# Normalised block of windowed attention and gated convolution with residual

A Trainium2 kernel in raw Bass for eight cores, and a series of changes to it. Each change is traced through the code, then its result is given.

Each core normalises 1280 rows of `x_ext`, transposes them into `hT`, and runs every projection as 32 accumulating matmuls per PSUM bank with weights streamed through a four-slot ring. Attention is a generator whose steps are emitted between the matmuls of the next head's projections. The gated convolution and the two sigmoid merges follow, with intermediates spilled to DRAM scratch. The last phase computes eight output tiles of 128 tokens: `evac` multiplies PSUM by `gpost` into `oA` or `oB`, and `finish` normalises each tile, adds four quarters of `x` held in `xr` or in `oA[2]` and `oA[3]`, and stores them. Every order between queues comes from tickets, a semaphore with a count, which `_waits` turns into waits and drops when that queue has already waited for as much.

## The inputs

The reference program's inputs, by name, type and shape, before any split over the cores:

~~~text
x: float32 [1, 8192, 4096]
norm_pre: float32 [1, 4096]
w_in: float32 [1, 4096, 34816]
b_merge: float32 [1, 8192]
attn_sink: float32 [1, 32]
conv_w: float32 [1, 3, 4096]
conv_b: float32 [1, 4096]
w_attn_out: float32 [1, 4096, 4096]
w_conv_out: float32 [1, 4096, 4096]
w_out: float32 [1, 4096, 4096]
norm_post: float32 [1, 4096]
~~~

## The kernel

This version passes the check below.

~~~python
import numpy as np
import ml_dtypes
from contextlib import ExitStack
import concourse.bass as bass
import concourse.mybir as mybir
from concourse.bass_utils import run_bass_kernel_spmd
F32 = mybir.dt.float32
BF16 = mybir.dt.bfloat16
AF = mybir.ActivationFunctionType
ALU = mybir.AluOpType
AX = mybir.AxisListType
D = 4096
S = 8192
NCORES = 8
TOK = S // NCORES
EXT = TOK + 256
KC = D // 128
HD = 128
NQH = 32
NKVH = 8
EPS = 1e-6
SCALE = HD ** -0.5
NSLOT = 4
T_Q = 0
T_K = 32
T_V = 40
T_AG = 48
T_CB = 80
T_CC = 112
T_CX = 144
T_CG = 176
T_MA = 208
T_MB = 240
N_IN = 272
SB_CONST = 16512
SB_RING = SB_CONST + 6144
SB_X = SB_RING + NSLOT * 8192
SB_R = SB_X + KC * EXT * 2
SB_R2 = SB_R + KC * TOK * 2
SB_END = 229344
ENGS = ("pe", "act", "dve", "pool", "sp")
COMPUTE = ("pe", "act", "dve")
class Sem:
    def __init__(self, h):
        self.h = h
        self.count = 0
class Ctx:
    def __init__(self, nc, es):
        self.nc = nc
        self.es = es
        self.esem = {e: Sem(es.enter_context(nc.semaphore("sq_" + e))) for e in COMPUTE}
        self.waited = {e: {} for e in ENGS}
        self.ops = {e: [] for e in ENGS}
    def new_sem(self, name):
        return Sem(self.es.enter_context(self.nc.semaphore(name)))
    def _waits(self, eng, waits):
        best = {}
        for t in waits:
            if t is not None and best.get(t[0], 0) < t[1]:
                best[t[0]] = t[1]
        out = []
        for s, v in best.items():
            if self.waited[eng].get(s, 0) < v:
                self.waited[eng][s] = v
                out.append((s.h, v))
        return out
    def op(self, eng, fn, waits=(), signal=True):
        w = self._waits(eng, waits)
        inc = None
        ticket = None
        if signal:
            s = self.esem[eng]
            s.count += 1
            inc = (s.h, 1)
            ticket = (s, s.count)
        self.ops[eng].append((fn, w, inc))
        return ticket
    def dma(self, eng, out, in_, dsem, waits=()):
        w = self._waits(eng, waits)
        dsem.count += 16
        self.ops[eng].append((lambda e: e.dma_start(out=out, in_=in_), w, (dsem.h, 16)))
        return (dsem, dsem.count)
    def wait_only(self, eng, waits):
        w = self._waits(eng, waits)
        if w:
            self.ops[eng].append((None, w, None))
    def done(self, *engs):
        return [(self.esem[e], self.esem[e].count) for e in engs if self.esem[e].count]
    def run(self):
        ops = self.ops
        def replay(e, lst):
            for fn, w, inc in lst:
                for (h, v) in w:
                    e.wait_ge(h, v)
                if fn is None:
                    continue
                ins = fn(e)
                if inc is not None:
                    ins.then_inc(inc[0], inc[1])
        with self.nc.Block() as block:
            @block.tensor
            def _(e):
                replay(e, ops["pe"])
            @block.scalar
            def _(e):
                replay(e, ops["act"])
            @block.vector
            def _(e):
                replay(e, ops["dve"])
            @block.gpsimd
            def _(e):
                replay(e, ops["pool"])
            @block.sync
            def _(e):
                replay(e, ops["sp"])
class Ring:
    def __init__(self, cx, slots):
        self.cx = cx
        self.slots = slots
        self.lds = {e: [cx.new_sem("wld_%s%d" % (e, i)) for i in range(len(slots))] for e in ("pool", "sp")}
        self.free = [None] * len(slots)
        self.n = 0
    def load(self, src, eng="pool", waits=()):
        i = self.n % len(self.slots)
        self.n += 1
        t = self.cx.dma(eng, self.slots[i][:], src, self.lds[eng][i], waits=[self.free[i]] + list(waits))
        return i, t
def fl(*ts):
    o = []
    for t in ts:
        if isinstance(t, list):
            o.extend(fl(*t))
        elif t is not None:
            o.append(t)
    return o
def build_nc():
    nc = bass.Bass("TRN2", target_bir_lowering=False)
    din = lambda name, shape, dt=F32: nc.dram_tensor(name, shape, dt, kind="ExternalInput").ap()
    x_ext = din("x_ext", [EXT, D])
    w_in = din("w_in", [N_IN, 128, D])
    w_a = din("w_a", [KC, 128, D])
    w_b = din("w_b", [KC, 128, D])
    w_o = din("w_o", [KC, 128, D])
    bm_d = din("bm", [128, 64])
    sink_d = din("sinkb", [128, NQH])
    convw_d = din("convw", [128, 3 * KC])
    convb_d = din("convb", [128, KC])
    gpost_d = din("gpost", [128, D])
    gprebc_d = din("gprebc", [128, D])
    identb_d = din("identb", [128, 128], BF16)
    onesb_d = din("onesb", [128, 128], BF16)
    masks_d = din("masks", [128, 4 * 128], BF16)
    rm_d = din("rmat", [128, 128])
    cos_d = din("cosT", [32, EXT])
    sin_d = din("sinT", [32, EXT])
    out_d = nc.dram_tensor("out", [TOK, D], F32, kind="ExternalOutput").ap()
    dscr = lambda name, shape, dt: nc.dram_tensor(name, shape, dt, kind="Internal").ap()
    ag_sp = dscr("ag_sp", [KC, 128, TOK], BF16)
    ma_sp = dscr("ma_sp", [KC, 128, TOK], F32)
    gb_sp = dscr("gb_sp", [KC, 128, TOK], F32)
    wo_bf = dscr("wo_bf", [KC, 128, D], BF16)
    with ExitStack() as es:
        cx = Ctx(nc, es)
        at = lambda name, shape, dt, off: nc.alloc_sbuf_tensor_at(name, shape, dt, offset=off)
        cur = [SB_CONST]
        def const(name, shape, dt):
            n = shape[1] * (4 if dt == F32 else 2)
            t = at(name, shape, dt, cur[0])
            cur[0] += (n + 31) // 32 * 32
            assert cur[0] <= SB_RING
            return t
        bm = const("bm_s", [128, 64], F32)
        sinkb = const("sink_s", [128, NQH], F32)
        esink = const("esink_s", [128, NQH], F32)
        convw = const("convw_s", [128, 3 * KC], F32)
        convb = const("convb_s", [128, KC], F32)
        identb = const("identb_s", [128, 128], BF16)
        onesb = const("onesb_s", [128, 128], BF16)
        masks = const("masks_s", [128, 512], BF16)
        rmat = const("rmat_s", [128, 128], F32)
        ssq = const("ssq_s", [128, 64], F32)
        rso = const("rso_s", [128, 32], F32)
        st = const("st_s", [128, 40], F32)
        def region(base):
            pos = [base]
            def take(name, shape, dt):
                n = (4 if dt == F32 else 2)
                for s_ in shape[1:]:
                    n *= s_
                t = at(name, shape, dt, pos[0])
                pos[0] += (n + 31) // 32 * 32
                assert pos[0] <= SB_END, name
                return t
            return take
        slots = [at("wr%d" % i, [128, D], BF16, SB_RING + i * 8192) for i in range(NSLOT)]
        ring = Ring(cx, slots)
        banks = [es.enter_context(nc.psum_tensor("bank%d" % i, [128, 512], F32)) for i in range(8)]
        bfree = [[] for _ in range(8)]
        csem = cx.new_sem("const")
        xsem = [cx.new_sem("xld%d" % i) for i in range(2)]
        gsem = cx.new_sem("gprel")
        gsem2 = cx.new_sem("gpostl")
        tsem = cx.new_sem("tabs")
        ksem = cx.new_sem("kswap")
        ldq = [cx.new_sem("ldq%d" % i) for i in range(8)]
        spl = [cx.new_sem("spl%d" % i) for i in range(2)]
        gbs = [cx.new_sem("gbs%d" % i) for i in range(2)]
        mas = [cx.new_sem("mas%d" % i) for i in range(2)]
        wsem = cx.new_sem("wocast")
        osem = [cx.new_sem("ost%d" % i) for i in range(8)]
        xrs = [cx.new_sem("xr%d" % i) for i in range(8)]
        hT = at("hT", [128, KC, EXT], BF16, SB_X)
        OWN2 = [(128, 512), (640, 512)]
        OWNL = [(0, 512), (512, 512)]
        PAIRS = [(0, 1), (2, 3), (4, 5), (6, 7)]
        rhs_h = lambda kc, tok0, n: hT[:, kc, tok0:tok0 + n]
        def proj(src, rhs_fn, chunks, inter=None, every=4, kc_waits=None):
            si, lt = ring.load(src)
            wt = ring.slots[si][:].rearrange("p (k c) -> p k c", c=128)
            ticket = None
            for kc in range(KC):
                for ci, (tok0, n, bi) in enumerate(chunks):
                    waits = []
                    if kc == 0:
                        waits = fl(lt, bfree[bi])
                    if kc_waits is not None and ci == 0 and kc in kc_waits:
                        waits = waits + list(kc_waits[kc])
                    lastm = kc == KC - 1 and ci == len(chunks) - 1
                    fn = (lambda e, o=banks[bi][:, 0:n], l=wt[:, kc, :], r=rhs_fn(kc, tok0, n), s=(kc == 0), p=(kc == KC - 1):
                          e.matmul(o, l, r, start=s, stop=p))
                    ticket = cx.op("pe", fn, waits=waits, signal=lastm)
                if inter is not None and kc % every == every - 1 and kc != KC - 1:
                    next(inter, None)
            ring.free[si] = ticket
            return ticket
        P = region(SB_R)
        xt = [P("xt%d" % i, [128, D], F32) for i in range(2)]
        hnb = [P("hnb%d" % i, [128, D], BF16) for i in range(2)]
        junk = P("junk0", [128, D], BF16)
        gbc = P("gbc", [128, D], F32)
        ct = None
        for (s_t, d_t) in [(bm, bm_d), (sinkb, sink_d), (convw, convw_d), (convb, convb_d), (identb, identb_d),
                           (onesb, onesb_d), (masks, masks_d), (rmat, rm_d)]:
            ct = cx.dma("sp", s_t[:], d_t, csem)
        tgb = cx.dma("sp", gbc[:], gprebc_d, gsem)
        xt_free = [None, None]
        hn_free = [None, None]
        bbf = [banks[i][:].bitcast(BF16) for i in range(8)]
        junk_free = None
        for t in range(10):
            b = t % 2
            lt = cx.dma("sp", xt[b][:], x_ext[t * 128:(t + 1) * 128, :], xsem[b], waits=fl(xt_free[b]))
            t_sq = cx.op("act", lambda e, b=b, t=t: e.activation(junk[:], xt[b][:], AF.Square, accum_out=st[:, t:t + 1]),
                         waits=fl(lt, junk_free))
            junk_free = t_sq
            t1 = cx.op("dve", lambda e, t=t: e.tensor_scalar(st[:, 10 + t:11 + t], st[:, t:t + 1], 1.0 / D, EPS,
                                                              ALU.mult, ALU.add), waits=[t_sq])
            t2 = cx.op("act", lambda e, t=t: e.activation(st[:, 20 + t:21 + t], st[:, 10 + t:11 + t], AF.Sqrt),
                       waits=[t1])
            t3 = cx.op("dve", lambda e, t=t: e.reciprocal(st[:, 30 + t:31 + t], st[:, 20 + t:21 + t]), waits=[t2])
            t4 = cx.op("dve", lambda e, b=b, t=t: e.scalar_tensor_tensor(
                hnb[b][:], xt[b][:], st[:, 30 + t:31 + t], gbc[:], ALU.mult, ALU.mult),
                waits=fl(t3, lt, tgb, hn_free[b]))
            xt_free[b] = [t4, t_sq]
            tp = None
            for g in range(4):
                bi = b * 4 + g
                for i in range(8):
                    kc = g * 8 + i
                    tp = cx.op("pe", lambda e, bi=bi, i=i, b=b, kc=kc: e.transpose(
                        bbf[bi][:, i * 128:(i + 1) * 128], hnb[b][:, kc * 128:(kc + 1) * 128], identb[:]),
                        waits=fl(t4, ct, bfree[bi]) if i == 0 else (), signal=(i == 7))
                src = bbf[bi][:, :].rearrange("p (k d) -> p k d", d=128)
                dst = hT[:, g * 8:(g + 1) * 8, t * 128:(t + 1) * 128]
                if g % 2 == 0:
                    ev = cx.op("act", lambda e, src=src, dst=dst: e.activation(dst, src, AF.Copy), waits=[tp])
                else:
                    ev = cx.op("dve", lambda e, src=src, dst=dst: e.tensor_copy(dst, src), waits=[tp])
                bfree[bi] = [ev]
            hn_free[b] = tp
        cx.wait_only("pe", fl(bfree))
        P = region(SB_R)
        kT = P("kT", [128, NKVH, EXT], BF16)
        vtok = P("vtok", [128, 10, 1024], BF16)
        cosT = P("cosT_s", [32, EXT], F32)
        sinS = P("sinS_s", [32, EXT], F32)
        att_base = SB_R + 2 * 20480 + 2 * EXT * 4
        P = region(att_base)
        k32 = P("k32", [32, EXT], F32)
        ksw = P("ksw", [32, EXT], F32)
        kt1 = P("kt1", [32, EXT], F32)
        kt2 = P("kt2", [32, EXT], F32)
        vT_sb = [P("vTsb%d" % i, [128, EXT], BF16) for i in range(2)]
        fence = cx.done("pe", "act", "dve")
        tc1 = cx.dma("sp", cosT[:], cos_d, tsem, waits=fence)
        tc2 = cx.dma("sp", sinS[:], sin_d, tsem, waits=fence)
        cx.wait_only("act", cx.done("dve"))
        cx.wait_only("dve", cx.done("act"))
        sets = [(0, 1, 2), (3, 4, 5)]
        CH3 = [(0, 512), (512, 512), (1024, 256)]
        pending = None
        k_post = None
        vsb_free = [None, None]
        for ti in range(16):
            isk = ti < 8
            g = ti % 8
            bs = sets[ti % 2]
            tk = proj(w_in[(T_K if isk else T_V) + g], rhs_h, [(tok0, n, bs[i]) for i, (tok0, n) in enumerate(CH3)])
            if pending is not None:
                pending()
                pending = None
            if isk:
                for i, (tok0, n) in enumerate(CH3):
                    ea = cx.op("act", lambda e, g=g, i=i, tok0=tok0, n=n, bs=bs: e.activation(
                        kT[:, g, tok0:tok0 + n], banks[bs[i]][:, 0:n], AF.Copy), waits=[tk])
                    ed = cx.op("act", lambda e, i=i, tok0=tok0, n=n, bs=bs: e.activation(
                        k32[0:32, tok0:tok0 + n], banks[bs[i]][0:32, 0:n], AF.Copy), waits=fl(tk, k_post))
                    bfree[bs[i]] = [ed]
                d1 = cx.dma("sp", ksw[0:16, :], k32[16:32, :], ksem, waits=fl(ed, k_post))
                d2 = cx.dma("sp", ksw[16:32, :], k32[0:16, :], ksem, waits=fl(ed, k_post))
                o1 = cx.op("dve", lambda e: e.tensor_tensor(kt1[:], k32[:], cosT[:], ALU.mult),
                           waits=fl(ed, tc1, tc2, k_post))
                o2 = cx.op("dve", lambda e: e.tensor_tensor(kt2[:], ksw[:], sinS[:], ALU.mult),
                           waits=fl(d1, d2, tc2, k_post))
                k_post = cx.op("dve", lambda e, g=g: e.tensor_tensor(kT[0:32, g, :], kt1[:], kt2[:], ALU.add),
                               waits=[o1, o2, ea])
            else:
                vb = ti % 2
                for i, (tok0, n) in enumerate(CH3):
                    ea = cx.op("act", lambda e, vb=vb, i=i, tok0=tok0, n=n, bs=bs: e.activation(
                        vT_sb[vb][:, tok0:tok0 + n], banks[bs[i]][:, 0:n], AF.Copy), waits=fl(tk, vsb_free[vb]))
                    bfree[bs[i]] = [ea]
                def post(g=g, vb=vb, ea=ea):
                    for t in range(10):
                        bi = 6 + t // 5
                        tpt = cx.op("pe", lambda e, bi=bi, t=t, vb=vb: e.transpose(
                            bbf[bi][:, (t % 5) * 128:(t % 5 + 1) * 128], vT_sb[vb][:, t * 128:(t + 1) * 128], identb[:]),
                            waits=fl(ea, bfree[bi]) if t % 5 == 0 else (), signal=(t % 5 == 4))
                        if t % 5 == 4:
                            c1 = cx.op("dve", lambda e, g=g, bi=bi, t=t: e.tensor_copy(
                                vtok[:, t - 4:t + 1, g * 128:(g + 1) * 128],
                                bbf[bi][:, 0:640].rearrange("p (t d) -> p t d", d=128)), waits=[tpt])
                            bfree[bi] = [c1]
                    vsb_free[vb] = tpt
                pending = post
        pending()
        P = region(att_base)
        qT = [P("qT%d" % i, [128, TOK], BF16) for i in range(2)]
        q32 = P("q32", [128, TOK], F32)
        qsw = P("qsw", [32, TOK], F32)
        sg = [P("sg%d" % i, [128, TOK], F32) for i in range(2)]
        pT = [P("pT%d" % i, [128, 384], BF16) for i in range(3)]
        sgt = P("sgt", [128, TOK], F32)
        rden = P("rden", [128, 512], F32)
        agf = P("agf", [128, 512], F32)
        agout = [P("agout%d" % i, [128, TOK], BF16) for i in range(2)]
        cx.wait_only("act", cx.done("dve", "pe"))
        cx.wait_only("dve", cx.done("act", "pe"))
        t_es = cx.op("act", lambda e: e.activation(esink[:], sinkb[:], AF.Exp), waits=[ct])
        A = (0, 1)
        B = (2, 3)
        A_free = fl(bfree[0], bfree[1])
        B_free = fl(bfree[2], bfree[3])
        q_ready = [None, None]
        q_free = [None, None]
        sg_ready = [None, None]
        sg_free = [None, None]
        sgt_free = None
        rot_free = None
        s_free = [fl(bfree[4]), fl(bfree[5])]
        pT_free = [None, None, None]
        acc_free = fl(bfree[6], bfree[7])
        ag_free = [None, None]
        cnt = {"s": 0, "p": 0}
        ag_spill = []
        rden_free = None
        agf_free = None
        def attention(h):
            nonlocal acc_free, rden_free, agf_free
            g = h // 4
            hb = h % 2
            last_s = None
            for hf in range(2):
                tiles = list(range(4 * hf, 4 * hf + 6))
                info = {}
                def emit_S(t):
                    nonlocal last_s
                    n_lo = max(t - 2, 4 * hf)
                    n_hi = min(t, 4 * hf + 3)
                    N = (n_hi - n_lo + 1) * 128
                    si = cnt["s"] % 2
                    cnt["s"] += 1
                    pi = cnt["p"] % 3
                    cnt["p"] += 1
                    sb_ = banks[4 + si]
                    mlist = []
                    for n in range(n_lo, n_hi + 1):
                        mi = None
                        if n == t:
                            mi = 0 if t == 0 else 1
                        elif n == t - 2:
                            mi = 3 if t == 9 else 2
                        if mi is not None:
                            mlist.append(((n - n_lo) * 128, mi))
                    ts = cx.op("pe", lambda e, sb_=sb_, t=t, n_lo=n_lo, N=N: e.matmul(
                        sb_[:, 0:N], kT[:, g, t * 128:(t + 1) * 128], qT[hb][:, n_lo * 128:n_lo * 128 + N],
                        start=True, stop=True), waits=fl(q_ready[hb], s_free[si]), signal=(len(mlist) == 0))
                    for k_, (off, mi) in enumerate(mlist):
                        lastm = (k_ == len(mlist) - 1)
                        ts = cx.op("pe", lambda e, sb_=sb_, off=off, mi=mi: e.matmul(
                            sb_[:, off:off + 128], identb[:], masks[:, mi * 128:(mi + 1) * 128],
                            start=False, stop=True, skip_group_check=True), signal=lastm)
                    last_s = ts
                    te = cx.op("act", lambda e, sb_=sb_, pi=pi, N=N: e.activation(
                        pT[pi][:, 0:N], sb_[:, 0:N], AF.Exp, scale=SCALE), waits=fl(ts, pT_free[pi], t_es))
                    s_free[si] = [te]
                    info[t] = (pi, n_lo, N, te)
                def emit_PV(t):
                    pi, n_lo, N, te = info[t]
                    c0 = (n_lo - 4 * hf) * 128
                    first = (t == tiles[0])
                    cx.op("pe", lambda e, t=t, pi=pi, c0=c0, N=N, first=first: e.matmul(
                        banks[6][:, c0:c0 + N], vtok[:, t, g * 128:(g + 1) * 128], pT[pi][:, 0:N],
                        start=first, stop=True, skip_group_check=True),
                        waits=fl(te, acc_free if first else None), signal=False)
                    td = cx.op("pe", lambda e, pi=pi, c0=c0, N=N, first=first: e.matmul(
                        banks[7][:, c0:c0 + N], onesb[:], pT[pi][:, 0:N],
                        start=first, stop=True, skip_group_check=True), signal=True)
                    pT_free[pi] = td
                    return td
                emit_S(tiles[0])
                yield
                td = None
                for i, t in enumerate(tiles):
                    if i + 1 < len(tiles):
                        emit_S(tiles[i + 1])
                    td = emit_PV(t)
                    yield
                e1 = cx.op("act", lambda e, h=h: e.activation(rden[:], banks[7][:], AF.Ln, bias=esink[:, h:h + 1]),
                           waits=fl(td, t_es, rden_free))
                e2 = cx.op("act", lambda e: e.activation(rden[:], rden[:], AF.Exp, scale=-1.0), waits=[e1])
                e3 = cx.op("dve", lambda e: e.tensor_tensor(agf[:], banks[6][:], rden[:], ALU.mult),
                           waits=fl(e2, td, agf_free))
                e4 = cx.op("dve", lambda e, hf=hf, hb=hb: e.tensor_tensor(
                    agout[hb][:, hf * 512:(hf + 1) * 512], agf[:], sg[hb][:, hf * 512:(hf + 1) * 512],
                    ALU.mult), waits=fl(e3, sg_ready[hb], ag_free[hb]))
                acc_free = [e3, e1]
                rden_free = e3
                agf_free = e4
            q_free[hb] = last_s
            sg_free[hb] = e4
            dsp = cx.dma("sp", ag_sp[h], agout[hb][:], spl[hb], waits=[e4])
            ag_free[hb] = dsp
            ag_spill.append(dsp)
        for h in range(NQH + 1):
            gen = attention(h - 1) if h >= 1 else None
            if h < NQH:
                hb = h % 2
                bfree[0] = bfree[1] = fl(A_free)
                tq = proj(w_in[T_Q + h], rhs_h, [(tok0, n, A[i]) for i, (tok0, n) in enumerate(OWN2)], inter=gen)
                for i in range(2):
                    ea = cx.op("act", lambda e, hb=hb, i=i: e.activation(
                        qT[hb][:, i * 512:(i + 1) * 512], banks[A[i]][:, :], AF.Copy), waits=fl(tq, q_free[hb]))
                    ed = cx.op("act", lambda e, i=i: e.activation(
                        q32[:, i * 512:(i + 1) * 512], banks[A[i]][:, :], AF.Copy), waits=fl(tq, rot_free))
                def rot_hook(hb=hb, ea=ea, ed=ed):
                    nonlocal A_free, rot_free
                    for i in range(2):
                        tr = cx.op("pe", lambda e, i=i: e.matmul(
                            banks[A[i]][:, :], rmat[:], q32[:, i * 512:(i + 1) * 512], start=True, stop=True),
                            waits=fl(ea, ed, ct), signal=(i == 1))
                    for i in range(2):
                        ev = cx.op("act", lambda e, i=i: e.activation(
                            qsw[:, i * 512:(i + 1) * 512], banks[A[i]][0:32, :], AF.Copy), waits=fl(tr, rot_free))
                    o1 = cx.op("dve", lambda e: e.tensor_tensor(q32[0:32, :], q32[0:32, :], cosT[:, 128:128 + TOK],
                                                                ALU.mult), waits=fl(tr, ed, rot_free))
                    o2 = cx.op("dve", lambda e: e.tensor_tensor(qsw[:], qsw[:], sinS[:, 128:128 + TOK], ALU.mult),
                               waits=fl(ev, rot_free))
                    o3 = cx.op("dve", lambda e, hb=hb: e.tensor_tensor(qT[hb][0:32, :], q32[0:32, :], qsw[:], ALU.add),
                               waits=fl(o1, o2, ea, q_free[hb]))
                    rot_free = o3
                    A_free = [ea, ed, ev]
                    q_ready[hb] = [o3, ea]
                A_free = [ea, ed]
                q_ready[hb] = None
                def g_inter(gen=gen, hook=rot_hook):
                    step = 0
                    fin = gen is None
                    while True:
                        if step == 1:
                            hook()
                        if not fin:
                            try:
                                next(gen)
                            except StopIteration:
                                fin = True
                        step += 1
                        yield
                bfree[2] = bfree[3] = fl(B_free)
                tg = proj(w_in[T_AG + h], rhs_h, [(tok0, n, B[i]) for i, (tok0, n) in enumerate(OWN2)],
                          inter=g_inter())
                for i in range(2):
                    a1 = cx.op("act", lambda e, i=i: e.activation(
                        sgt[:, i * 512:(i + 1) * 512], banks[B[i]][:, :], AF.Exp, scale=-1.0), waits=fl(tg, sgt_free))
                    a2 = cx.op("act", lambda e, i=i: e.activation(
                        sgt[:, i * 512:(i + 1) * 512], sgt[:, i * 512:(i + 1) * 512], AF.Ln, bias=1.0), waits=[a1])
                    ea = cx.op("act", lambda e, i=i: e.activation(
                        sgt[:, i * 512:(i + 1) * 512], sgt[:, i * 512:(i + 1) * 512], AF.Exp, scale=-1.0), waits=[a2])
                    eb = cx.op("dve", lambda e, hb=hb, i=i: e.tensor_tensor(
                        sg[hb][:, i * 512:(i + 1) * 512], banks[B[i]][:, :], sgt[:, i * 512:(i + 1) * 512],
                        ALU.mult), waits=fl(ea, sg_free[hb]))
                sgt_free = eb
                B_free = [ea, eb]
                sg_ready[hb] = eb
            if gen is not None:
                for _ in gen:
                    pass
        bfree[0] = bfree[1] = fl(A_free)
        bfree[2] = bfree[3] = fl(B_free)
        bfree[4], bfree[5] = s_free
        bfree[6] = bfree[7] = fl(acc_free)
        np_ = [0]
        def pair():
            p = PAIRS[np_[0] % 4]
            np_[0] += 1
            return p
        P = region(SB_R)
        agT = P("agT", [128, KC, TOK], BF16)
        gA = [P("gA%d" % i, [128, TOK], F32) for i in range(2)]
        mst = [P("mst%d" % i, [128, TOK], F32) for i in range(2)]
        fence = cx.done("pe", "act", "dve") + ag_spill[-2:]
        cx.wait_only("act", fence)
        cx.wait_only("dve", fence)
        lds = []
        for q in range(8):
            lds.append(cx.dma("sp", agT[:, q * 4:(q + 1) * 4, :], ag_sp[q * 4:(q + 1) * 4].rearrange("j p t -> p j t"),
                              ldq[q], waits=fence))
        rhs_ag = lambda kc, tok0, n: agT[:, kc, tok0:tok0 + n]
        gA_ready = [None, None]
        gA_free = [None, None]
        mst_free = [None, None]
        ma_spill = []
        def emit_LA(j):
            pb = pair()
            tL = proj(w_in[T_MA + j], rhs_h, [(tok0, n, pb[i]) for i, (tok0, n) in enumerate(OWN2)])
            for i in range(2):
                ea = cx.op("act", lambda e, i=i, j=j, pb=pb: e.activation(
                    gA[j % 2][:, i * 512:(i + 1) * 512], banks[pb[i]][:, :], AF.Sigmoid, bias=bm[:, j:j + 1]),
                    waits=fl(tL, gA_free[j % 2]))
                bfree[pb[i]] = [ea]
            gA_ready[j % 2] = ea
        def emit_YA(j):
            pa = pair()
            tY = proj(w_a[j], rhs_ag, [(tok0, n, pa[i]) for i, (tok0, n) in enumerate(OWNL)],
                      kc_waits=({q * 4: [lds[q]] for q in range(8)} if j == 0 else None))
            for i in range(2):
                vm = cx.op("dve", lambda e, i=i, j=j, pa=pa: e.tensor_tensor(
                    mst[j % 2][:, i * 512:(i + 1) * 512], banks[pa[i]][:, :], gA[j % 2][:, i * 512:(i + 1) * 512],
                    ALU.mult), waits=fl(tY, gA_ready[j % 2], mst_free[j % 2]))
                bfree[pa[i]] = [vm]
            gA_free[j % 2] = vm
            dsp = cx.dma("sp", ma_sp[j], mst[j % 2][:], spl[j % 2], waits=[vm])
            mst_free[j % 2] = dsp
            ma_spill.append(dsp)
        emit_LA(0)
        emit_LA(1)
        for j in range(KC):
            emit_YA(j)
            if j + 2 < KC:
                emit_LA(j + 2)
        cbT = at("cbT", [128, KC, TOK], BF16, SB_R)
        P = region(SB_R2)
        Csb = P("Csb", [128, 1026], F32)
        u = P("u", [128, 1026], F32)
        c0t = P("c0t", [128, TOK], F32)
        c2t = P("c2t", [128, TOK], F32)
        tB = P("tB", [128, TOK], F32)
        sgc = P("sgc", [128, TOK], F32)
        fence = cx.done("act", "dve") + ma_spill[-2:]
        cx.wait_only("act", fence)
        cx.wait_only("dve", fence)
        PA = (0, 1, 2)
        PB = (3, 4, 5)
        CH342 = [(127, 342), (469, 342), (811, 342)]
        u_free = None
        c2_free = None
        tB_free = None
        wo_cast = None
        for c in range(KC):
            tC = proj(w_in[T_CC + c], rhs_h, [(tok0, n, PA[i]) for i, (tok0, n) in enumerate(CH342)])
            for i in range(3):
                ea = cx.op("act", lambda e, i=i: e.activation(Csb[:, i * 342:(i + 1) * 342], banks[PA[i]][:, 0:342],
                                                               AF.Copy), waits=fl(tC, u_free))
                bfree[PA[i]] = [ea]
            tX = proj(w_in[T_CX + c], rhs_h, [(tok0, n, PB[i]) for i, (tok0, n) in enumerate(CH342)])
            for i in range(3):
                ed = cx.op("dve", lambda e, i=i: e.tensor_tensor(u[:, i * 342:(i + 1) * 342],
                                                                 Csb[:, i * 342:(i + 1) * 342],
                                                                 banks[PB[i]][:, 0:342], ALU.mult),
                           waits=fl(tX, ea, c2_free))
                bfree[PB[i]] = [ed]
            a0 = cx.op("act", lambda e, c=c: e.activation(c0t[:], u[:, 1:1025], AF.Identity, bias=convb[:, c:c + 1],
                                                          scale=convw[:, KC + c:KC + c + 1]), waits=fl(ed, c2_free))
            v1 = cx.op("dve", lambda e, c=c: e.scalar_tensor_tensor(c0t[:], u[:, 0:1024], convw[:, c:c + 1], c0t[:],
                                                                     ALU.mult, ALU.add), waits=fl(a0, ed))
            v2 = cx.op("dve", lambda e, c=c: e.scalar_tensor_tensor(c2t[:], u[:, 2:1026],
                                                                     convw[:, 2 * KC + c:2 * KC + c + 1], c0t[:],
                                                                     ALU.mult, ALU.add), waits=fl(v1, tB_free))
            u_free = v2
            tBk = proj(w_in[T_CB + c], rhs_h, [(tok0, n, PA[i]) for i, (tok0, n) in enumerate(OWN2)])
            for i in range(2):
                vb = cx.op("dve", lambda e, i=i: e.tensor_tensor(tB[:, i * 512:(i + 1) * 512], banks[PA[i]][:, :],
                                                                 c2t[:, i * 512:(i + 1) * 512], ALU.mult),
                           waits=fl(tBk, v2, tB_free))
                bfree[PA[i]] = [vb]
            c2_free = vb
            tG = proj(w_in[T_CG + c], rhs_h, [(tok0, n, PB[i]) for i, (tok0, n) in enumerate(OWN2)])
            for i in range(2):
                eg = cx.op("act", lambda e, i=i: e.activation(sgc[:, i * 512:(i + 1) * 512], banks[PB[i]][:, :],
                                                               AF.Silu), waits=fl(tG, tB_free))
                bfree[PB[i]] = [eg]
            tB_free = cx.op("dve", lambda e, c=c: e.tensor_tensor(cbT[:, c, :], tB[:], sgc[:], ALU.mult),
                            waits=fl(eg, vb))
            wo_cast = cx.dma("pool", wo_bf[c], w_o[c], wsem)
        cb_done = tB_free
        P = region(SB_R2)
        gst = [P("gst%d" % i, [128, TOK], F32) for i in range(2)]
        gld = [P("gld%d" % i, [128, TOK], F32) for i in range(2)]
        cx.wait_only("act", cx.done("dve"))
        gst_free = [None, None]
        gb_spill = []
        for j in range(KC):
            pb = pair()
            tL = proj(w_in[T_MB + j], rhs_h, [(tok0, n, pb[i]) for i, (tok0, n) in enumerate(OWN2)])
            for i in range(2):
                ea = cx.op("act", lambda e, i=i, j=j, pb=pb: e.activation(
                    gst[j % 2][:, i * 512:(i + 1) * 512], banks[pb[i]][:, :], AF.Sigmoid, bias=bm[:, 32 + j:33 + j]),
                    waits=fl(tL, gst_free[j % 2]))
                bfree[pb[i]] = [ea]
            gst_free[j % 2] = cx.dma("sp", gb_sp[j], gst[j % 2][:], spl[j % 2], waits=[ea])
            gb_spill.append(gst_free[j % 2])
        h_done = tL
        P = region(SB_X)
        mT = [P("mT%d" % i, [128, KC, 512], BF16) for i in range(2)]
        mld = [P("mld%d" % i, [128, TOK], F32) for i in range(2)]
        tYb = P("tYb", [128, TOK], F32)
        rhs_cb = lambda kc, tok0, n: cbT[:, kc, tok0:tok0 + n]
        gld_free = [cb_done, cb_done]
        mld_free = [h_done, h_done]
        tYb_free = None
        m_done = None
        for j in range(KC):
            jb = j % 2
            pa = pair()
            lg = cx.dma("sp", gld[jb][:], gb_sp[j], gbs[jb], waits=fl(gb_spill[j], gld_free[jb]))
            lm = cx.dma("sp", mld[jb][:], ma_sp[j], mas[jb], waits=fl(ma_spill[j], mld_free[jb]))
            tY = proj(w_b[j], rhs_cb, [(tok0, n, pa[i]) for i, (tok0, n) in enumerate(OWNL)],
                      kc_waits={0: [cb_done]} if j == 0 else None)
            for i in range(2):
                vm = cx.op("dve", lambda e, i=i, jb=jb, pa=pa: e.tensor_tensor(
                    tYb[:, i * 512:(i + 1) * 512], banks[pa[i]][:, :], gld[jb][:, i * 512:(i + 1) * 512],
                    ALU.mult), waits=fl(tY, lg, tYb_free))
                bfree[pa[i]] = [vm]
            gld_free[jb] = vm
            for i in range(2):
                m_done = cx.op("dve", lambda e, i=i, j=j, jb=jb: e.tensor_tensor(
                    mT[i][:, j, :], tYb[:, i * 512:(i + 1) * 512], mld[jb][:, i * 512:(i + 1) * 512], ALU.add),
                    waits=fl(vm, lm))
            tYb_free = m_done
            mld_free[jb] = m_done
        P = region(SB_R)
        oA = [P("oA%d" % i, [128, D], F32) for i in range(4)]
        xr = [P("xr%d" % i, [128, 1024], F32) for i in range(6)]
        oB = [at("oB%d" % i, [128, D], F32, SB_X + i * 16384) for i in range(2)]
        gpost = at("gpost_s", [128, D], F32, SB_X + KC * TOK * 2)
        ojunk = at("ojunk", [128, 512], BF16, SB_END - 1056)
        cb_read = cx.done("pe")
        tgp = cx.dma("pool", gpost[:], gpost_d, gsem2, waits=fl(m_done))
        cx.wait_only("sp", [wo_cast])
        o_tile = oA + oB + oA[:2]
        xbuf = {}
        for tt in (0, 1, 2, 3, 6, 7):
            for p in range(4):
                n = len(xbuf)
                xbuf[tt, p] = (xr[n % 6][:], n % 6)
        for tt in (4, 5):
            for p in range(4):
                xbuf[tt, p] = (oA[tt - 2][:, p * 1024:(p + 1) * 1024], 6 + (tt - 4))
        xb_free = [fl(gld_free, gb_spill[-2:])] * 6
        xload = {}
        junk_t = None
        store_done = [None] * 8
        stores = []
        last_mm = [None] * 8
        ev = {}
        def load_x(tt, p):
            buf, bi = xbuf[tt, p]
            xload[tt, p] = cx.dma("pool", buf, x_ext[(tt + 1) * 128:(tt + 2) * 128, p * 1024:(p + 1) * 1024], xrs[bi],
                                  waits=fl(xb_free[bi]))
        def load_w(c):
            return [ring.load(wo_bf[c * 4 + q], eng="sp") for q in range(4)]
        def mm(half, base, sl, t, kc):
            si, lt = sl[kc // 8]
            wt = ring.slots[si][:].rearrange("p (k n) -> p k n", n=512)
            waits = [lt] if kc % 8 == 0 else []
            if kc == 0:
                waits = waits + fl(bfree[base + t], m_done)
            fn = (lambda e, o=banks[base + t][:, :], l=mT[half][:, kc, t * 128:(t + 1) * 128], r=wt[:, kc % 8, :],
                  s=(kc == 0), p=(kc == KC - 1): e.matmul(o, l, r, start=s, stop=p))
            freed = kc % 8 == 7 and t == 3
            tk = cx.op("pe", fn, waits=waits, signal=(freed or kc == KC - 1))
            if freed:
                ring.free[si] = tk
            if kc == KC - 1:
                last_mm[half * 4 + t] = tk
        def evac(base, tt, c):
            nonlocal junk_t
            b = base + tt % 4
            sq = cx.op("act", lambda e, b=b, tt=tt, c=c: e.activation(
                ojunk[:], banks[b][:], AF.Square, accum_out=ssq[:, tt * 8 + c:tt * 8 + c + 1]),
                waits=fl(last_mm[tt], junk_t))
            junk_t = sq
            w = []
            if c == 0:
                if tt < 4:
                    w = cb_read
                elif tt < 6:
                    w = [last_mm[3]]
                else:
                    w = fl(store_done[tt - 6])
            cp = cx.op("dve", lambda e, b=b, tt=tt, c=c: e.tensor_tensor(
                o_tile[tt][:, c * 512:(c + 1) * 512], banks[b][:], gpost[:, c * 512:(c + 1) * 512], ALU.mult),
                waits=fl(sq, tgp, w))
            bfree[b] = [cp]
            ev[tt] = (sq, cp)
        def finish(tt, eng, after=()):
            sq, cp = ev[tt]
            r1 = cx.op("dve", lambda e, tt=tt: e.reduce_sum(rso[:, tt:tt + 1], ssq[:, tt * 8:tt * 8 + 8], AX.X),
                       waits=[sq])
            r2 = cx.op("dve", lambda e, tt=tt: e.tensor_scalar(rso[:, 8 + tt:9 + tt], rso[:, tt:tt + 1], 1.0 / D,
                                                                EPS, ALU.mult, ALU.add), waits=[r1])
            r3 = cx.op("act", lambda e, tt=tt: e.activation(rso[:, 16 + tt:17 + tt], rso[:, 8 + tt:9 + tt], AF.Sqrt),
                       waits=[r2])
            r4 = cx.op("dve", lambda e, tt=tt: e.reciprocal(rso[:, 24 + tt:25 + tt], rso[:, 16 + tt:17 + tt]),
                       waits=[r3])
            for p in range(4):
                buf, bi = xbuf[tt, p]
                a = p * 1024
                v = cx.op("dve", lambda e, tt=tt, buf=buf, a=a: e.scalar_tensor_tensor(
                    o_tile[tt][:, a:a + 1024], o_tile[tt][:, a:a + 1024], rso[:, 24 + tt:25 + tt], buf,
                    ALU.mult, ALU.add), waits=fl(r4, xload[tt, p], cp))
                if bi < 6:
                    xb_free[bi] = [v]
                sd = cx.dma(eng, out_d[tt * 128:(tt + 1) * 128, a:a + 1024], o_tile[tt][:, a:a + 1024], osem[tt],
                            waits=[v])
                if p < len(after):
                    load_x(*after[p])
            store_done[tt] = sd
            stores.append(sd)
        for half in range(2):
            for c in range(8):
                base = 4 * (np_[0] % 2)
                np_[0] += 1
                sl = load_w(c)
                if half == 0 and c == 6:
                    for p in range(6):
                        load_x(p // 4, p % 4)
                if half == 1 and c == 7:
                    for t in range(4):
                        for kc in range(KC):
                            mm(half, base, sl, t, kc)
                        evac(base, 4 + t, c)
                        finish(4 + t, "sp", [(7, 2), (7, 3)] if t == 2 else ())
                    continue
                for kc in range(KC):
                    for t in range(4):
                        mm(half, base, sl, t, kc)
                for t in range(4):
                    evac(base, half * 4 + t, c)
                if half == 0 and c == 7:
                    finish(0, "pool", [(1, 2), (1, 3), (2, 0), (2, 1)])
                    finish(1, "pool", [(2, 2), (2, 3), (3, 0), (3, 1)])
                if half == 1 and c == 0:
                    finish(2, "pool", [(3, 2), (3, 3), (6, 0), (6, 1)])
                if half == 1 and c == 1:
                    finish(3, "pool", [(6, 2), (6, 3), (7, 0), (7, 1)])
                if half == 1 and c == 2:
                    for tt in (4, 5):
                        lx = cx.dma("pool", oA[tt - 2][:], x_ext[(tt + 1) * 128:(tt + 2) * 128, :], xrs[2 + tt],
                                    waits=fl(store_done[tt - 2]))
                        for p in range(4):
                            xload[tt, p] = lx
        cx.wait_only("sp", stores)
        cx.wait_only("pool", stores)
        cx.run()
        return nc
def _tiles(w, n):
    r, c = w.shape
    return np.ascontiguousarray(w.reshape(r // 128, 128, c // n, n).transpose(2, 1, 0, 3)).reshape(c // n, 128, r // 128 * n)
def _host_prep(x, norm_pre, w_in, b_merge, attn_sink, conv_w, conv_b, w_attn_out, w_conv_out, w_out, norm_post):
    f32 = np.float32
    x2 = np.asarray(x, f32).reshape(S, D)
    w_in2 = _tiles(np.asarray(w_in, f32).reshape(D, -1), 128)
    w_a2 = _tiles(np.asarray(w_attn_out, f32).reshape(D, D), 128)
    w_b2 = _tiles(np.asarray(w_conv_out, f32).reshape(D, D), 128)
    w_o2 = np.ascontiguousarray(np.asarray(w_out, f32).reshape(4, 8, 128, 8, 512).transpose(3, 0, 2, 1, 4)).reshape(KC, 128, D)
    bm = np.ascontiguousarray(np.asarray(b_merge, f32).reshape(64, 128).T)
    sinkb = np.ascontiguousarray(np.broadcast_to(np.asarray(attn_sink, f32).reshape(1, NQH), (128, NQH)))
    cw = np.asarray(conv_w, f32).reshape(3, KC, 128)
    convw = np.ascontiguousarray(cw.transpose(2, 0, 1).reshape(128, 3 * KC))
    convb = np.ascontiguousarray(np.asarray(conv_b, f32).reshape(KC, 128).T)
    gpost = np.ascontiguousarray(np.broadcast_to(np.asarray(norm_post, f32).reshape(1, D), (128, D)))
    gprebc = np.ascontiguousarray(np.broadcast_to(np.asarray(norm_pre, f32).reshape(1, D), (128, D)))
    identb = np.eye(128, dtype=f32).astype(ml_dtypes.bfloat16)
    onesb = np.ones((128, 128), dtype=f32).astype(ml_dtypes.bfloat16)
    jj = np.arange(128)[:, None]
    ii = np.arange(128)[None, :]
    NEG = np.float32(-30000.0)
    mL = np.where(jj >= ii, np.float32(0.0), NEG).astype(f32)
    mR = np.where(jj <= ii, np.float32(0.0), NEG).astype(f32)
    full = np.full((128, 128), NEG, f32)
    rmat = np.zeros((128, 128), f32)
    for p in range(16):
        rmat[p + 16, p] = 1.0
        rmat[p, p + 16] = 1.0
    rot = 32
    inv_freq = (np.float32(500000.0) ** (-np.arange(0, rot, 2, dtype=f32) / np.float32(rot))).astype(f32)
    xpad = np.zeros((S + 256, D), f32)
    xpad[128:128 + S] = x2
    in_maps = []
    for c in range(NCORES):
        pos = (np.arange(EXT, dtype=np.int64) + c * TOK - 128)
        posf = np.clip(pos, 0, S - 1).astype(f32)
        ang = (posf[:, None] * inv_freq[None, :]).astype(f32)
        cosv = np.cos(ang).astype(f32).T
        sinv = np.sin(ang).astype(f32).T
        cosT = np.ascontiguousarray(np.concatenate([cosv, cosv], axis=0))
        sinS = np.ascontiguousarray(np.concatenate([-sinv, sinv], axis=0))
        masks = np.concatenate([full if c == 0 else mL, mL, mR, full if c == NCORES - 1 else mR], axis=1)
        in_maps.append({
            "x_ext": np.ascontiguousarray(xpad[c * TOK:c * TOK + EXT]),
            "w_in": w_in2, "w_a": w_a2, "w_b": w_b2, "w_o": w_o2,
            "bm": bm, "sinkb": sinkb, "convw": convw, "convb": convb, "gpost": gpost, "gprebc": gprebc,
            "identb": identb, "onesb": onesb,
            "masks": np.ascontiguousarray(masks).astype(ml_dtypes.bfloat16),
            "cosT": cosT, "sinT": sinS, "rmat": rmat,
        })
    return in_maps
def kernel(x, norm_pre, w_in, b_merge, attn_sink, conv_w, conv_b, w_attn_out, w_conv_out, w_out, norm_post):
    in_maps = _host_prep(x, norm_pre, w_in, b_merge, attn_sink, conv_w, conv_b, w_attn_out, w_conv_out, w_out,
                         norm_post)
    nc = build_nc()
    res = run_bass_kernel_spmd(nc, in_maps, core_ids=list(range(NCORES)))
    outs = [np.asarray(r["out"], dtype=np.float32) for r in res.results]
    return np.concatenate(outs, axis=0).reshape(1, S, D)
~~~

## The check

Each version is built for the chip and then run in the instruction-level simulator with its race detector on. The run must end, and the outputs must be finite and agree with the reference within bounds. A version can fail by a data race (a PSUM bank conflict among them), a semaphore race, a deadlock, NaN or inf, wrong values, a read of memory that it has not written, or a refusal by the build. The simulator fills memory that was never written with NaN and refuses most reads of bytes that still belong to an earlier tile.

## Change 1, to the kernel above

This one passes the check and is taken as given; a later change starts from it.

~~~diff
--- before.py
+++ after.py
@@ -686,7 +686,7 @@
         for tt in (4, 5):
             for p in range(4):
                 xbuf[tt, p] = (oA[tt - 2][:, p * 1024:(p + 1) * 1024], 6 + (tt - 4))
-        xb_free = [fl(gld_free, gb_spill[-2:])] * 6
+        xb_free = [fl(gld_free, gb_spill[-2:])] * 6 + [None] * 2
         xload = {}
         junk_t = None
         store_done = [None] * 8
@@ -695,8 +695,9 @@
         ev = {}
         def load_x(tt, p):
             buf, bi = xbuf[tt, p]
+            w = fl(xb_free[bi]) if bi < 6 else fl(store_done[tt - 2])
             xload[tt, p] = cx.dma("pool", buf, x_ext[(tt + 1) * 128:(tt + 2) * 128, p * 1024:(p + 1) * 1024], xrs[bi],
-                                  waits=fl(xb_free[bi]))
+                                  waits=w)
         def load_w(c):
             return [ring.load(wo_bf[c * 4 + q], eng="sp") for q in range(4)]
         def mm(half, base, sl, t, kc):
~~~

## Change 2, to the kernel above

~~~diff
--- before.py
+++ after.py
@@ -791,7 +791,6 @@
                         for p in range(4):
                             xload[tt, p] = lx
         cx.wait_only("sp", stores)
-        cx.wait_only("pool", stores)
         cx.run()
         return nc
 def _tiles(w, n):
~~~

The change removes the final wait of the gpsimd queue on `stores`, leaving the same wait on the sync queue alone. Two things are to be checked: whether the sync queue's wait covers the full count of every `osem`, including those raised by stores issued from "pool", and whether every other transfer issued from "pool" is waited for by some engine before the kernel ends.

`finish` appends the last `sd` of its tile to `stores`, which gives eight tickets, one per `osem[tt]`. Each tile is stored in four pieces of 1024 columns, every piece adds 16, and the ticket carries 64, the whole total of its semaphore. Tiles 0 to 3 are stored from "pool" and tiles 4 to 7 from "sp", but the wait names only the semaphore. `cx.wait_only("sp", stores)` therefore waits for 64 on all eight, and 64 is reached only when all four pieces of a tile have landed.

The other "pool" transfers each have a waiter. The tensor queue waits for `lt` of every ring load at its first matmul. The 32 casts into `wo_bf` raise `wsem` to 512, and `cx.wait_only("sp", [wo_cast])` asks for that count. `evac` waits for `tgp`. `finish` waits for every `xload[tt, p]`: counts up to 64 on `xrs[0]` to `xrs[5]`, and 16 on `xrs[6]` and `xrs[7]`. Those waits precede the final stores, so nothing is left in flight at the end.

Verdict: it passes the check.

Result: the version passed the check.

## Change 3, on top of change 2

~~~diff
--- before.py
+++ after.py
@@ -207,8 +207,9 @@
         gbs = [cx.new_sem("gbs%d" % i) for i in range(2)]
         mas = [cx.new_sem("mas%d" % i) for i in range(2)]
         wsem = cx.new_sem("wocast")
-        osem = [cx.new_sem("ost%d" % i) for i in range(8)]
-        xrs = [cx.new_sem("xr%d" % i) for i in range(8)]
+        osem = [[cx.new_sem("ost%d_%d" % (i, p)) for p in range(4)] if i < 2 else [cx.new_sem("ost%d" % i)] * 4
+                for i in range(8)]
+        xrs = [cx.new_sem("xr%d" % i) for i in range(10)]
         hT = at("hT", [128, KC, EXT], BF16, SB_X)
         OWN2 = [(128, 512), (640, 512)]
         OWNL = [(0, 512), (512, 512)]
@@ -686,7 +687,8 @@
         for tt in (4, 5):
             for p in range(4):
                 xbuf[tt, p] = (oA[tt - 2][:, p * 1024:(p + 1) * 1024], 6 + (tt - 4))
-        xb_free = [fl(gld_free, gb_spill[-2:])] * 6
+        xb_free = [fl(gld_free, gb_spill[-2:])] * 6 + [[]] * 4
+        stored = {}
         xload = {}
         junk_t = None
         store_done = [None] * 8
@@ -721,13 +723,10 @@
                 waits=fl(last_mm[tt], junk_t))
             junk_t = sq
             w = []
-            if c == 0:
-                if tt < 4:
-                    w = cb_read
-                elif tt < 6:
-                    w = [last_mm[3]]
-                else:
-                    w = fl(store_done[tt - 6])
+            if tt >= 6 and c % 2 == 0:
+                w = [stored[tt - 6, c // 2]]
+            elif c == 0:
+                w = cb_read if tt < 4 else [last_mm[3]]
             cp = cx.op("dve", lambda e, b=b, tt=tt, c=c: e.tensor_tensor(
                 o_tile[tt][:, c * 512:(c + 1) * 512], banks[b][:], gpost[:, c * 512:(c + 1) * 512], ALU.mult),
                 waits=fl(sq, tgp, w))
@@ -745,18 +744,23 @@
                        waits=[r3])
             for p in range(4):
                 buf, bi = xbuf[tt, p]
-                a = p * 1024
-                v = cx.op("dve", lambda e, tt=tt, buf=buf, a=a: e.scalar_tensor_tensor(
-                    o_tile[tt][:, a:a + 1024], o_tile[tt][:, a:a + 1024], rso[:, 24 + tt:25 + tt], buf,
-                    ALU.mult, ALU.add), waits=fl(r4, xload[tt, p], cp))
+                n = 512 if tt == 7 and p == 3 else 1024
+                for a in range(p * 1024, (p + 1) * 1024, n):
+                    v = cx.op("dve", lambda e, tt=tt, x=buf[:, a - p * 1024:a - p * 1024 + n], a=a, n=n:
+                              e.scalar_tensor_tensor(o_tile[tt][:, a:a + n], o_tile[tt][:, a:a + n],
+                                                     rso[:, 24 + tt:25 + tt], x, ALU.mult, ALU.add),
+                              waits=fl(r4, xload[tt, p], cp))
+                    sd = cx.dma(eng, out_d[tt * 128:(tt + 1) * 128, a:a + n], o_tile[tt][:, a:a + n], osem[tt][p],
+                                waits=[v])
                 if bi < 6:
                     xb_free[bi] = [v]
-                sd = cx.dma(eng, out_d[tt * 128:(tt + 1) * 128, a:a + 1024], o_tile[tt][:, a:a + 1024], osem[tt],
-                            waits=[v])
+                elif tt == 4 and p < 2:
+                    xb_free[8 + p] = [v]
                 if p < len(after):
                     load_x(*after[p])
+                stored[tt, p] = sd
             store_done[tt] = sd
-            stores.append(sd)
+            stores.extend([stored[tt, p] for p in range(4)])
         for half in range(2):
             for c in range(8):
                 base = 4 * (np_[0] % 2)
@@ -770,7 +774,7 @@
                         for kc in range(KC):
                             mm(half, base, sl, t, kc)
                         evac(base, 4 + t, c)
-                        finish(4 + t, "sp", [(7, 2), (7, 3)] if t == 2 else ())
+                        finish(4 + t, "sp", [(7, 2), (7, 3)] if t == 0 else ())
                     continue
                 for kc in range(KC):
                     for t in range(4):
~~~

The change gives each quarter of output tiles 0 and 1 its own store semaphore, splits the last quarter's final step, and issues the `(7, 2)` and `(7, 3)` loads from `finish(4)`. Two things are to be checked: whether `evac` overwrites each part of `oA[0]` and `oA[1]` only after its `stored` ticket, and whether those loads wait for the last reader of the buffers `xbuf` gives them.

`o_tile[6]` is `oA[0]` and `o_tile[7]` is `oA[1]`. `evac` writes 512 columns per `c`, so `c` of 2p and 2p+1 fill quarter p, and at even `c` it waits for `stored[tt - 6, c // 2]`. For tiles 0 and 1 quarter p has `osem[tt][p]` to itself and one store, so its count of 16 means landed. Odd `c` sits behind that wait on the same vector queue. This place holds.

`xbuf` takes `n % 6`, so `xr[4]` receives (1,0), (2,2), (6,0) and (7,2), which raise `xrs[4]` to 16, 32, 48 and 64. The load of (6,0) waited for `xb_free[4]`, the step of `finish(2)` that read (2,2). `finish(4)` is built before `finish(6)`, so its load of (7,2) finds that same entry, and `_waits` drops it as already waited for on "pool".

`finish(6)` reads `xr[4]` for `p = 0` after a wait for 48 only. No line holds the fourth load until that read is done, so (7,2) can overwrite (6,0) under it. `xr[5]` has the same fault with (6,1) and (7,3).

Verdict: it fails with a data race.

Result: the version failed with a data race.

~~~text
RaceCondition: Single-core race (core 0)
READ(xr4_119) without proper synchronization with prior op WRITE(xr4_119) that updates xr4 to 64, but this READ only waited on xr4 >= 48. The prior op is SDMA packets on SWDGE queue 0 (qPoolDynamic) engines 0,1,2,3,4,5,6,7,8,9,10,11,12,13,14,15 (#409 on engine 0).
Prior Instruction I-35511 :  PL DMACopy out=[dt.float32@xr4_119_set:[[1024, 128], [1, 1024]]] in=[dt.float32@x_ext_set+4196352:[[4096, 128], [1, 1024]]] queue=qPoolDynamic mode=Copy oob_is_err=True cce_op=AluOpType.bypass single_packet=False ant_dge_precooked=False  update:S[xr4]+=16
[cut]
~~~

## Change 4, to the kernel above

~~~diff
--- before.py
+++ after.py
@@ -770,7 +770,7 @@
                         for kc in range(KC):
                             mm(half, base, sl, t, kc)
                         evac(base, 4 + t, c)
-                        finish(4 + t, "sp", [(7, 2), (7, 3)] if t == 2 else ())
+                        finish(4 + t, "sp", [(7, 2), (7, 3)] if t == 0 else ())
                     continue
                 for kc in range(KC):
                     for t in range(4):
~~~

The change issues the loads of `x` quarters `(7, 2)` and `(7, 3)` from `finish(4)` instead of `finish(6)`. Two things are to be checked: whether `xb_free[4]` and `xb_free[5]` name, when `load_x` reads them, the last reader of the data held in `xr[4]` and `xr[5]`, and whether each `finish` that reads those buffers finds the quarter its `xload` ticket on `xrs[4]` or `xrs[5]` stands for.

`xbuf` numbers the quarters of tiles 0, 1, 2, 3, 6 and 7 in order and takes `n % 6`. `xr[4]` thus holds (1,0), (2,2), (6,0), (7,2) in turn, and `xr[5]` holds (1,1), (2,3), (6,1), (7,3). `finish(2)` sets `xb_free[4]` and `xb_free[5]` to its own `v` and then loads (6,0) and (6,1). The only reader of those two is `finish(6)`, which is built after `finish(4)`. When `finish(4)` calls `load_x(7, 2)`, `xb_free[4]` still names the reader of (2,2), and "pool" has waited for it already, so `_waits` emits nothing.

`finish(4)` and `finish(5)` take `x` from `oA[2]` and `oA[3]`. `finish(6)` reads `xr[4]` at `p = 0` on a wait for `xrs[4]` at 48, the third load. The fourth load, which brings it to 64, stands on "pool" directly behind the full-row loads, with no wait for that read. It can therefore write `xr[4]` before or while the step into `oA[0]` consumes it, and (6,0) is lost. `xr[5]` fails alike at `p = 1`.

Verdict: it fails with a data race.

Result: the version failed with a data race.

~~~text
RaceCondition: Single-core race (core 0)
READ(xr4_119) without proper synchronization with prior op WRITE(xr4_119) that updates xr4 to 64, but this READ only waited on xr4 >= 48. The prior op is SDMA packets on SWDGE queue 0 (qPoolDynamic) engines 0,1,2,3,4,5,6,7,8,9,10,11,12,13,14,15 (#409 on engine 0).
Prior Instruction I-35504 :  PL DMACopy out=[dt.float32@xr4_119_set:[[1024, 128], [1, 1024]]] in=[dt.float32@x_ext_set+4196352:[[4096, 128], [1, 1024]]] queue=qPoolDynamic mode=Copy oob_is_err=True cce_op=AluOpType.bypass single_packet=False ant_dge_precooked=False  update:S[xr4]+=16
[cut]
~~~

## Change 5, on top of change 1

~~~diff
--- before.py
+++ after.py
@@ -787,10 +787,8 @@
                     finish(3, "pool", [(6, 2), (6, 3), (7, 0), (7, 1)])
                 if half == 1 and c == 2:
                     for tt in (4, 5):
-                        lx = cx.dma("pool", oA[tt - 2][:], x_ext[(tt + 1) * 128:(tt + 2) * 128, :], xrs[2 + tt],
-                                    waits=fl(store_done[tt - 2]))
                         for p in range(4):
-                            xload[tt, p] = lx
+                            load_x(tt, p)
         cx.wait_only("sp", stores)
         cx.wait_only("pool", stores)
         cx.run()
~~~

The change replaces the one full-row load into each of `oA[2]` and `oA[3]` by four quarter loads through `load_x`. Two things are to be checked: whether `store_done[2]` and `store_done[3]` make every quarter load wait for all stores out of its tile, and whether each `xload[tt, p]` count on the shared `xrs[6]` or `xrs[7]` guarantees that quarter `p` itself has landed when `finish` reads it.

`store_done[2]` and `store_done[3]` are set by `finish(2)` and `finish(3)`, at `c` of 0 and 1 of the second half, before these loads are built at `c == 2`. Each is the count 64 on `osem[2]` or `osem[3]`, the sum of four stores of 16, so it means that all four have landed. The first quarter load of a tile carries that wait. `_waits` drops it for the next three, which are issued behind it on the same queue. This place holds.

The four loads of tile 4 all raise `xrs[6]`, so their tickets are 16, 32, 48 and 64, and no wait stands between them: all four can be in flight together. In the Trainium skill, "DMA: Bandwidth & Descriptors" says that each of 16 engines posts its own +1 and that engines finish independently. Four engines done with all four loads already make 16, while the other twelve may have landed nothing of quarter 0.

`finish(4)` at `p = 0` waits only for 16 on `xrs[6]` and then reads `oA[2][:, 0:1024]`. That count does not identify the first load.

Verdict: it fails with a semaphore race.

Result: the version failed with a semaphore race.

~~~text
SemaphoreRace: DVE (I-34690) waits for semaphore $147 xr6 >= 16, which can be met by Pool (I-35507) (incremented it to 16) and also by Pool (I-35510) (incremented it to 64): on hardware the wait may pass after either.
~~~

## Change 6, to the kernel above

~~~diff
--- before.py
+++ after.py
@@ -686,7 +686,7 @@
         for tt in (4, 5):
             for p in range(4):
                 xbuf[tt, p] = (oA[tt - 2][:, p * 1024:(p + 1) * 1024], 6 + (tt - 4))
-        xb_free = [fl(gld_free, gb_spill[-2:])] * 6
+        xb_free = [fl(gld_free, gb_spill[-2:])] * 6 + [None] * 2
         xload = {}
         junk_t = None
         store_done = [None] * 8
@@ -786,10 +786,8 @@
                     finish(3, "pool", [(6, 2), (6, 3), (7, 0), (7, 1)])
                 if half == 1 and c == 2:
                     for tt in (4, 5):
-                        lx = cx.dma("pool", oA[tt - 2][:], x_ext[(tt + 1) * 128:(tt + 2) * 128, :], xrs[2 + tt],
-                                    waits=fl(store_done[tt - 2]))
                         for p in range(4):
-                            xload[tt, p] = lx
+                            load_x(tt, p)
         cx.wait_only("sp", stores)
         cx.wait_only("pool", stores)
         cx.run()
~~~

The change adds two `None` entries to `xb_free` and replaces the full-row loads into `oA[2]` and `oA[3]` by four `load_x` calls each. Two things are to be checked: whether each quarter load is ordered after the stores that read `oA[2]` and `oA[3]` under `osem[2]` and `osem[3]`, and whether each `xload[tt, p]` count on `xrs[6]` or `xrs[7]` proves that quarter `p` has landed.

`xb_free[6]` and `xb_free[7]` are `None`, and `fl(None)` is empty, so no quarter load waits for `osem[2]` or `osem[3]`. The stores out of `oA[2]` and `oA[3]` were issued earlier from "pool" as well, over the same 128 partitions. The Trainium skill, "DMA: Bandwidth & Descriptors", grants that within one queue of one engine an earlier descriptor has finished reading when a later one completes. The stores read what the loads write, so their order rests on that rule, with no wait for the stores' own semaphores.

That rule says nothing of what a count is made of. Tile 4's four loads raise `xrs[6]` to 16, 32, 48 and 64 with no wait between them. The same page has each of 16 engines post its own +1 per transfer, engines finishing independently. Sixteen increments can come from four engines that finished all four loads, with quarter 0 missing on the other twelve.

`finish(4)` waits for 16 at `p = 0` and reads the first quarter of `oA[2]`. Later loads can satisfy that wait too. `xrs[7]` repeats this for tile 5.

Verdict: it fails with a semaphore race.

Result: the version failed with a semaphore race.

~~~text
SemaphoreRace: DVE (I-34690) waits for semaphore $147 xr6 >= 16, which can be met by Pool (I-35506) (incremented it to 16) and also by Pool (I-35509) (incremented it to 64): on hardware the wait may pass after either.
~~~
